# A change to a kernel

A Trainium2 kernel in raw Bass. Each change is traced through the code before it is run; then its result is given, and at the end why.

## The inputs

From the reference program:

~~~python
D_MODEL = 1024
BATCH = 1
SEQ = 128
DEPTH = 2
DEC_BATCH = 1
DEC_SEQ = 256
PAST_LEN = 128
GRID_W = 64
CHUNK = 128
QBLOCK = 128
WINDOW = 128
ROPE_THETA = 10000.0
EPS = 1e-6
NEG_INF = -1e30
A_WIDTH = 512
A_GROUPS = 4
A_GDIM = A_WIDTH // A_GROUPS
B_HEADS = 8
B_KV_HEADS = 2
B_GROUP = B_HEADS // B_KV_HEADS
B_HEAD_DIM = 64
B_WIDTH = B_HEADS * B_HEAD_DIM
B_SCALE = B_HEAD_DIM ** -0.5
EVEN_IN = 2 * A_WIDTH + B_WIDTH + 2 * B_KV_HEADS * B_HEAD_DIM
EVEN_SPLIT = (A_WIDTH, 2 * A_WIDTH, 2 * A_WIDTH + B_WIDTH, 2 * A_WIDTH + B_WIDTH + B_KV_HEADS * B_HEAD_DIM)
C_HEADS = 16
C_Q_LORA = 384
C_KV_LORA = 256
C_NOPE = 64
C_ROPE = 32
C_QK = C_NOPE + C_ROPE
C_V = 64
C_SCALE = C_QK ** -0.5
ODD_IN = C_Q_LORA + C_KV_LORA + C_ROPE
N_GROUPS = 4
EXPERTS_PER_GROUP = 8
N_EXPERTS = N_GROUPS * EXPERTS_PER_GROUP
TOP_K = 2
D_EXPERT = 256
kernel_name = "hybrid_diffusion_prefix_trunk_step"
f32 = jnp.float32
~~~

The reference program's inputs, by name, type and shape:

~~~text
x_prompt: float32 [1, 128, 1024]
x_sample: float32 [1, 256, 1024]
cache_l0_k: float32 [1, 128, 2, 64]
cache_l0_v: float32 [1, 128, 2, 64]
cache_l1_ckv: float32 [1, 128, 256]
cache_l1_kpe: float32 [1, 128, 32]
c: float32 [1, 1024]
c_ctx: float32 [1024]
l0_g_norm1: float32 [1024]
l0_g_norm2: float32 [1024]
l0_w_ada: float32 [1024, 6144]
l0_b_ada: float32 [6144]
l0_w_in: float32 [1024, 1792]
l0_g_vnorm: float32 [512]
l0_w_s: float32 [4, 128, 128]
l0_b_s: float32 [4, 128]
l0_g_q: float32 [64]
l0_g_k: float32 [64]
l0_sink: float32 [8]
l0_w_o: float32 [1024, 1024]
l0_w_rg: float32 [1024, 4]
l0_b_rg: float32 [4]
l0_w_re: float32 [1024, 32]
l0_b_re: float32 [32]
l0_w1: float32 [32, 1024, 256]
l0_w3: float32 [32, 1024, 256]
l0_w2: float32 [32, 256, 1024]
l1_g_norm1: float32 [1024]
l1_g_norm2: float32 [1024]
l1_w_ada: float32 [1024, 6144]
l1_b_ada: float32 [6144]
l1_w_in: float32 [1024, 672]
l1_g_qa: float32 [384]
l1_w_uq: float32 [384, 1536]
l1_g_kva: float32 [256]
l1_w_ukv: float32 [256, 2048]
l1_g_q: float32 [96]
l1_g_k: float32 [96]
l1_w_o: float32 [1024, 1024]
l1_w_rg: float32 [1024, 4]
l1_b_rg: float32 [4]
l1_w_re: float32 [1024, 32]
l1_b_re: float32 [32]
l1_w1: float32 [32, 1024, 256]
l1_w3: float32 [32, 1024, 256]
l1_w2: float32 [32, 256, 1024]
~~~

## The kernel

This version passes the check below. Parts that the changes do not touch are left out, as marked.

~~~python
import math
from contextlib import ExitStack
import numpy as np
import concourse.bass as bass
from concourse import mybir
P = 128
D = 1024
KD = D // P
NT = 3
N_LAYERS = 2
EPS = 1e-6
NEG = -1e30
# ... lines 13 to 20 left out
QK = 96
# ... lines 22 to 77 left out
    both = np.stack([x["c_ctx"].reshape(P, KD), x["c"].reshape(P, KD)], 1).reshape(P, 2 * KD)
# ... lines 79 to 124 left out
SEMS = """cond_in x_in con_in late_in rows_in ov_turns_sp ov_turns_act v_out cache_in ring_full0 ring_full1 ring_full2 ring_full3 ring_full4 ring_full5
# ... lines 126 to 131 left out
 q_roots e_act e_dve kqT_in_psum kqT_act kqT_dve exp1_ready probs1_ready prompt_y prompt_x ada_full0 ada_full1 ada_used
# ... lines 133 to 137 left out
def trunk(nc, A, O, Y, M, H):
# ... lines 139 to 141 left out
    with ctx:
        S = {name: ctx.enter_context(nc.semaphore(name)) for name in SEMS}
# ... lines 144 to 163 left out
        W = sb("scratch", 10 * D)
# ... lines 165 to 173 left out
        ps = ctx.enter_context(nc.psum_tensor("psum", [P, 8, 512], f32))
# ... lines 175 to 193 left out
        hT = view(W, 0, NT, KD, P)
        h3 = view(W, 3 * D, NT, D)
# ... lines 196 to 226 left out
        def catT_of(n):
            return view(W, 6144 + n % 2 * D, KD, P)
        def tmp_of(n):
            return view(W, 8192 if n < 3 else 5120, D)
        hp = view(W, 0, NT, KD, P)
        h2T = view(W, 3072, 2, KD, P)
        rows = view(W, 3072, 2, NT, 2 * SLOTS)
        silu = W[64:128, 4480:4736]
        hh = W[:, 4736:4992]
        hhT = view(W, 5120, 2, 2, SLOTS)
        ysb = view(W, 5376, 2, 512)
        def pair(t, k):
            return view(W, 6144 + (2 * t + k) * D, D) if t < 2 else view(AB, (2 + k) * D, D)
        slotm = view(W, 6400, NT, NB)
        RB = 8704
        picks = view(W, RB, (NT + 1) * NE)
        gexp = view(W, RB + 128, NT, NG)
        e21 = view(W, RB + 140, NT)
        xT = view(W, 6656, 2, KD, 2 * SLOTS)
        xg = view(AB, 0, 2, D)
        xT_over = view(AB, 2048, KD, SLOTS)
        rows_over = view(AB, 2560, NT, SLOTS)
        y_over = view(AB, 2752, 512)
        H_BANK = ((2, 0, 4), (2, 6, 4))
        LOGITS_BANK = (6, 0)
        def h_bank(stage, t):
            return H_BANK[stage // 2][t] if stage % 2 else 2 * t
        def cond_of(t):
            return 0 if t == 0 else 1
        MIX0 = [(t, i) for t in range(NT) for i in range(4)]
        def batches(l):
            return [(n, t, i) for n, (t, i) in enumerate(MIX0)]
        ATT1 = [("prompt", q, 0) for q in range(4)] + [("sample", i, t) for i in range(KD) for t in (1, 2)]
        UNITS = [("kv", 0), ("q", 0), ("kv", 3), ("kv", 1), ("q", 1), ("kv", 2), ("q", 2)]
        UNITS = [(kind, t, hb) for kind, t in UNITS for hb in range(2)]
        C_ORDER = (0, 1, 3, 2)
        KEY_AT = {3: 0, 1: 1, 2: 2, 0: 3}
# ... lines 264 to 269 stand in the diff
        def four(tile):
            return tile.rearrange("p (b h) c -> p b h c", b=2)
        def shift(l, c, k):
            return modT[:, l, (k % 4) * 8 + (k // 4) * 2 + c:(k % 4) * 8 + (k // 4) * 2 + c + 1]
        def scale(l, c, k):
            return modT[:, l, (k % 4) * 8 + (2 + k // 4) * 2 + c:(k % 4) * 8 + (2 + k // 4) * 2 + c + 1]
        block = ctx.enter_context(nc.Block())
        @block.sync
        def _(sp):
            def taken(l, q, n):
                if q == HEAD:
                    sp.wait_ge(S["ov_passed"], l + 1)
                else:
                    e = q if q < HEAD else q - 1
                    sp.wait_ge(S["up_done" if n < 2 else "down_done"], l * NE + e + 1)
            def free(unit):
                last = unit - RING
                if last >= U_MOE[0] and last < U_WIN1:
                    q, n = divmod(last - U_MOE[0], 3)
                    taken(0, q, n)
                elif last >= 0:
                    sp.wait_ge(S["units_used"], used(last))
            def load(unit, dst_floats, src, dims=None):
                slot = unit % RING
                free(unit)
                dst = ring[:, slot, 0:dst_floats]
                if dims:
                    dst = dst.rearrange("p (k n) -> p k n", k=dims)
                sp.dma_start(dst, src).then_inc(ring_full[slot], 16)
            def load_ada(l, r):
                rows_by_chunk = A[f"l{l}_w_ada"].rearrange("(p k) n -> k p n", k=KD)
                for k in range(KD):
                    load(U_ADA[l][r] + k, SLOT, rows_by_chunk[k, :, r * SLOT:(r + 1) * SLOT])
            def load_wo(l):
                for k in range(4):
                    load(U_WO[l] + k, 2 * D,
                         A[f"l{l}_w_o"][2 * k * P:(2 * k + 2) * P, :].rearrange("(k p) n -> p k n", p=P), 2)
            def load_expert(l, e, g, n):
                slot = (S_MOE[l] + 3 * g + n) % RING
                w = A[f"l{l}_{('w1', 'w3', 'w2')[n]}"]
                if n < 2:
                    src = w[bass.ds(e, 1)].rearrange("e (p k) f -> p (e k f)", k=KD)
                    dst = ring[:, slot, :]
                else:
                    src = w[bass.ds(e, 1)].rearrange("e (k p) d -> p (e k) d", p=P)
                    dst = ring[:, slot, :].rearrange("p (k d) -> p k d", k=2)
                return sp.dma_start(dst, src)
            def block_of(e):
                return e // 2 + e % 2 * PAIRS
            def load_experts(l):
# ... lines 320 to 324 left out
                for u, n in first:
                    unit = U_MOE[l] + 3 * u + n
                    if l and u == 0 and n == 0:
                        sp.wait_ge(S["scores_in_psum"], len(MIX0) + len(ATT1))
# ... lines 329 to 376 left out
            for dst, src in late_loads:
                sp.dma_start(dst, src).then_inc(S["late_in"], 16)
# ... lines 379 to 399 left out
            for k in range(KD):
# ... lines 401 to 403 left out
                if k == 1:
                    sp.wait_ge(S["kqT_in_psum"], len(UNITS))
# ... lines 406 to 410 left out
        def _(pe):
# ... lines 412 to 428 left out
            def transpose_modulation(l, bank):
                pe.wait_ge(S["m_ready"], 3 * l + 1)
                for k in range(4):
                    last = nc.tensor.transpose(ps[:, bank, k * P:(k + 1) * P], m0[:, k * P:(k + 1) * P], ident)
                last.then_inc(S["modT_in_psum"], 1)
            def transpose_h(stage, src, t):
                pe.wait_ge(S["h_ready"], 3 * stage + t + 1)
                for k in range(KD):
                    chunk = src[:, t, k, :] if stage % 2 else src[:, t, k * P:(k + 1) * P]
                    last = nc.tensor.transpose(ps[:, h_bank(stage, t) + k // 4, k % 4 * P:(k % 4 + 1) * P], chunk, ident)
                last.then_inc(S["hT_in_psum"], 1)
# ... lines 440 to 506 left out
            def out_projection(n):
                base = 4 + 2 * (n % 2)
# ... lines 509 to 514 left out
                for k in range(KD):
                    arrived(U_WO[0] + k // 2)
                    for hf in range(2):
                        last = nc.tensor.matmul(ps[:, base + hf, :], catT_of(n)[:, k, :],
# ... lines 519 to 567 left out
            def experts(l):
                base = l * NE
# ... lines 570 to 573 left out
                def step(e, u, g, i, pair=None, ahead=True):
                    par = u % 2
                    pe.wait_ge(S["xT_ready"], e + (base + 2 - par))
# ... lines 577 to 588 left out
                def down_step(e, u, g, i):
                    pe.wait_ge(S["hhT_ready"], e + (base + 1))
                    filled(g, 2, i)
                    pe.wait_ge(S["y_evac"], e + (base + 1))
                    down(u % 2, slot(g, 2)).then_inc(S["down_done"], 1)
                def rest(e):
                    pe.wait_ge(S["hh_ready"], e + (base + 1))
# ... lines 596 to 667 left out
            for t in range(NT):
                transpose_h(0, h3, t)
# ... lines 670 to 676 left out
            def project0(first, width, columns, signal):
                for k in range(KD):
# ... lines 679 to 682 left out
                    for t in range(NT):
                        for n, (c0, c1) in enumerate(columns):
                            at = k % 2 * width
                            last = nc.tensor.matmul(ps[:, 2 * t + n, 0:c1 - c0], hT[:, t, k, :],
# ... lines 687 to 697 left out
            pe.wait_ge(S["ws_ready"], 1)
            nc.tensor.transpose(ps[:, 6, 0:P], kc[:, :], ident).then_inc(S["kc_in_psum"], 1)
            pe.wait_ge(S["gelu_done"], 1)
            project0(U_WIN_QK, QKV, ((0, 512), (512, QKV)), None)
            pe.wait_ge(S["kc_ready"], 1)
            for t in range(NT):
                pe.wait_ge(S["v_ready"], t + 1)
                if t:
                    pe.wait_ge(S["a_ready"], t)
                for g in range(A_GROUPS):
                    last = nc.tensor.matmul(ps[:, 6, g * P:(g + 1) * P], wsT[:, g, :],
                                            va[:, t, g * P:(g + 1) * P], start=True, stop=True)
                last.then_inc(S["mixed_in_psum"], 1)
                for n in range(2 * KD + 2 * t, 2 * KD + 2 * t + 2):
                    ada_unit(0, n)
            for t in range(NT):
                if t == 0:
                    ada_unit(0, 3 * KD - 2)
                    ada_unit(0, 3 * KD - 1)
                pe.wait_ge(S["qk_ready"], t + 1)
                pe.wait_ge(S["z_act_done"], t + 1)
                for i in range(5):
                    out = ps[:, 2 * t, i * P:(i + 1) * P] if i < 4 else ps[:, 2 * t + 1, 0:P]
                    last = nc.tensor.transpose(out, qk[:, i * P:(i + 1) * P], ident)
                last.then_inc(S["qkT_in_psum"], 1)
            pe.wait_ge(S["qkT_ready"], 3)
            pe.wait_ge(S["a_ready"], 3)
            attention(0, batches(0), lambda n: [ada_unit(1, 2 * n), ada_unit(1, 2 * n + 1)] if n < KD else None)
            transpose_cat(0)
            transpose_cat(1)
            out_projection(0)
            transpose_cat(2)
            out_projection(1)
            transpose_h(1, hp, 0)
            out_projection(2)
            transpose_h(1, hp, 1)
# ... lines 734 to 742 stand in the diff
                        last = nc.tensor.matmul(ps[:, 2 * t + n, 0:c1 - c0], hT[:, t, k, :],
                                                ring[:, (U_WIN1 + u) % RING, c * ODD_IN + c0:c * ODD_IN + c1],
                                                start=k == 0, stop=k == KD - 1)
                    if t == 2 and k in (2, 5, 7):
                        last.then_inc(S["units_used"], 1)
                if t < 2:
                    last.then_inc(S["z1_in_psum"], 1)
            def transpose_c(t):
                n = C_ORDER.index(t)
                if t < 3:
                    pe.wait_ge(S["c_raw_act"], t + 1)
                    pe.wait_ge(S["c_raw_dve"], t + 1)
                else:
                    pe.wait_ge(S["cache_in"], 32)
                if n:
                    pe.wait_ge(S["cT_act"], c_count(C_ORDER[n - 1], (3,)))
                    pe.wait_ge(S["cT_dve"], n)
                else:
                    pe.wait_ge(S["y_evac"], NE + 2)
                if t < 3:
                    for k in range(3):
                        nc.tensor.transpose(ps[:, 6, k * P:(k + 1) * P], cqw[:, t, k * P:(k + 1) * P], ident)
                for k in range(2):
                    last = nc.tensor.transpose(ps[:, 7, k * P:(k + 1) * P], ckvw[:, t, k * P:(k + 1) * P], ident)
                last.then_inc(S["cT_in_psum"], 1)
            def expand(n):
                kind, t, hb = UNITS[n]
                p = n % 3
                if n < 3:
                    pe.wait_ge(S["c_read"], n + 1)
                    pe.wait_ge(S["c_raw_dve"], n + 1)
                pe.wait_ge(S["cT_dve"], c_count(t))
                if kind == "kv":
                    for k in range(2):
                        arrived(U_UKV + k)
                        for q in range(2):
                            at = hb * 1024 + q * 512
                            last = nc.tensor.matmul(ps[:, 2 * p + q, :], ckvT[:, t, k, :],
                                                    ring[:, (U_UKV + k) % RING, at:at + 512],
                                                    start=k == 0, stop=k == 1)
                else:
                    pe.wait_ge(S["cT_act"], c_count(t, (3,)))
                    for k in range(3):
                        arrived(U_UQ + k)
                        for q in range(2):
                            at = hb * 768 + q * 384
                            last = nc.tensor.matmul(ps[:, 2 * p + q, 0:384], cqT[:, t, k, :],
                                                    ring[:, (U_UQ + k) % RING, at:at + 384],
                                                    start=k == 0, stop=k == 2)
                last.then_inc(S["e_in_psum"], 1)
            def transpose_heads(n):
                pe.wait_ge(S["e_act"], n + 1)
                pe.wait_ge(S["e_squares"], n + 1)
                pe.wait_ge(S["e_dve"], n + 1)
                if n:
                    pe.wait_ge(S["kqT_act"], n)
                    pe.wait_ge(S["kqT_dve"], n)
                else:
                    pe.wait_ge(S["cT_act"], NT)
                    pe.wait_ge(S["cT_dve"], 4)
                for h in range(HALF):
                    last = nc.tensor.transpose(ps[0:QK, 6 + h // 4, h % 4 * P:(h % 4 + 1) * P], kw[:, n % 3, h, :], ident)
                    if n + 3 == len(UNITS) and h == 0:
                        last.then_inc(S["units_used"], 5)
# ... lines 807 to 814 stand in the diff
                        last = nc.tensor.matmul(ps[:, base, h * P:(h + 1) * P], qT1[0:QK, 0, 4 * i + h, :],
                                                kT1[0:QK, 4 * i + h, 3, :], start=True, stop=True)
                else:
                    for h in range(2):
                        last = nc.tensor.matmul(ps[:, base + h, 0:384], qT1[0:QK, t, 2 * i + h, :],
                                                kT1[0:QK, 2 * i + h, 0:3, :], start=True, stop=True)
                last.then_inc(S["scores_in_psum"], 1)
            def transpose_probs1(n):
                kind, i, t = ATT1[n]
                pe.wait_ge(S["probs1_ready"], n + 1)
                pe.wait_ge(S["pT_act"], len(MIX0) + n)
                pe.wait_ge(S["pT_dve"], len(MIX0) + n)
                for c in range(4 if kind == "prompt" else 6):
                    src = c if kind == "prompt" else c % 2 * 3 + c // 2
                    last = nc.tensor.transpose(ps[:, 4 + c // 4, c % 4 * P:(c % 4 + 1) * P],
                                               probs1[:, n % 2, src * P:(src + 1) * P], ident)
                last.then_inc(S["pT_in_psum"], 1)
            def weighted_values1(n):
                kind, i, t = ATT1[n]
                pe.wait_ge(S["pT_act"], len(MIX0) + n + 1)
                pe.wait_ge(S["pT_dve"], len(MIX0) + n + 1)
                pe.wait_ge(S["att_ready"], len(MIX0) + n)
                if kind == "prompt":
                    for h in range(4):
                        last = nc.tensor.matmul(ps[64 * (h % 2):64 * (h % 2) + 64, 6, h // 2 * P:(h // 2 + 1) * P],
                                                v1[:, 3, 4 * i + h, :], pT1[:, n % 2, h * P:(h + 1) * P], start=True, stop=True)
                else:
                    for c in range(3):
                        for h in range(2):
                            last = nc.tensor.matmul(ps[64 * h:64 * h + 64, 6, 0:P], v1[:, c, 2 * i + h, :],
                                                    pT1[:, n % 2, (2 * c + h) * P:(2 * c + h + 1) * P],
                                                    start=c == 0, stop=c == 2)
                last.then_inc(S["att_in_psum"], 1)
            def ada_last(k):
                pe.wait_ge(S[f"ada_full{k % 2}"], 16 * (k // 2 + 1))
                for j in range(4):
                    last = nc.tensor.matmul(ps[32 * j:32 * j + 32, 7, :], scT[:, k, :],
                                            ring[:, (U_UKV + k % 2) % RING, j * 512:(j + 1) * 512],
                                            start=k == 0, stop=k == KD - 1)
                last.then_inc(S["ada_used"], 1)
            def project_prompt(hf, ks):
                if ks[0] == 0:
                    if hf:
                        pe.wait_ge(S["prompt_x"], 1)
                    else:
                        pe.wait_ge(S["m_ready"], 6)
                        pe.wait_ge(S["att_ready"], len(MIX0) + 4)
                for k in ks:
                    arrived(U_WO[1] + k // 2)
                    last = nc.tensor.matmul(ps[:, 7, :], catT1[:, k, 0, :],
                                            ring[:, (U_WO[1] + k // 2) % RING,
                                                 k % 2 * D + hf * 512:k % 2 * D + (hf + 1) * 512],
                                            start=k == 0, stop=k == KD - 1)
                if ks[-1] == KD - 1:
                    last.then_inc(S["prompt_y"], 1)
            def between1(n):
                if n < KD:
                    ada_last(n)
                elif n < 2 * KD:
                    project_prompt((n - KD) // 4, (2 * (n % 4), 2 * (n % 4) + 1))
            def project_sample(t):
                pe.wait_ge(S["att_ready"], len(MIX0) + len(ATT1) - 2 + t)
                for k in range(KD):
                    for hf in range(2):
                        last = nc.tensor.matmul(ps[:, 4 * (t - 1) + hf, :], catT1[:, k, t, :],
                                                ring[:, (U_WO[1] + k // 2) % RING,
                                                     k % 2 * D + hf * 512:k % 2 * D + (hf + 1) * 512],
                                                start=k == 0, stop=k == KD - 1)
                    if t == 2 and k % 2:
# ... lines 884 to 889 stand in the diff
            project1(2)
            transpose_c(1)
            transpose_c(3)
            expand(0)
            transpose_c(2)
            expand(1)
# ... lines 896 to 907 stand in the diff
                if n:
                    weighted_values1(n - 1)
            weighted_values1(len(ATT1) - 1)
            project_sample(1)
            transpose_h(3, hp, 0)
            project_sample(2)
            transpose_h(3, hp, 1)
            router(1)
            experts(1)
        @block.scalar
        def _(act):
            chain = [0]
            def link(ins):
                chain[0] += 1
                ins.then_inc(S["act_chain"], 1)
                act.wait_ge(S["act_chain"], chain[0])
            act.dma_start(x[:, 0, :], A["x_prompt"].rearrange("a s d -> (a s) d")).then_inc(S["x_in"], 16)
            act.dma_start(x[:, 1:3, :], A["x_sample"].rearrange("a (t s) d -> s (a t) d", t=2)).then_inc(S["x_in"], 16)
            act.dma_start(con[:, :], A["shape_constants"]).then_inc(S["con_in"], 16)
            act.wait_ge(S["cond_in"], 16)
            act.wait_ge(S["tiles_cleared"], 1)
            nc.scalar.activation(scT[:, :, 0:2], cT[:, :, :].rearrange("p c k -> p k c"), ACT.Silu)\
                .then_inc(S["cond_ready"], 1)
            def rms(stage, tiles=range(NT)):
                if stage:
                    nc.scalar.activation(warm[:, :], eps[:, :], ACT.Sqrt)
                for t in tiles:
                    if stage:
                        act.wait_ge(S["x_updated"], 3 * stage + t - 2)
                    squares = view(W, t * D, D) if stage % 2 else h3[:, t, :]
                    link(nc.scalar.activation(squares, x[:, t, :], ACT.Square, accum_out=ss[:, t:t + 1]))
                    nc.scalar.activation(ss[:, 4 + t:5 + t], ss[:, t:t + 1], ACT.Sqrt, bias=eps[:, :],
                                         scale=1.0 / D).then_inc(S["rms_ready"], 1)
            def evac_h(stage, dst, t):
                act.wait_ge(S["hT_in_psum"], 3 * stage + t + 1)
                if stage % 2 and t == 2:
                    act.wait_ge(S["logits_in_psum"], 3 * (stage // 2) + 1)
                if stage == 2:
                    for k in range(4):
                        last = nc.scalar.activation(dst[:, t, k, :], ps[:, 2 * t, k * P:(k + 1) * P], ACT.Identity,
                                                    bias=shift(1, cond_of(t), k), scale=scale(1, cond_of(t), k))
                    last.then_inc(S["hT_act"], 1)
                    return
                nc.scalar.copy(dst[:, t % 2 if stage % 2 else t, 0:4, :],
                               ps[:, h_bank(stage, t), :].rearrange("p (k q) -> p k q", k=4)).then_inc(S["hT_act"], 1)
# ... lines 953 to 995 left out
            def experts(l):
                base = l * NE
                def gate(e, u):
                    act.wait_ge(S["up_done"], e + (base + 1))
                    nc.scalar.activation(silu, ps[0:64, 2 + u % 2, 0:DE], ACT.Silu).then_inc(S["silu_ready"], 1)
                def evac_hh(e, u):
                    act.wait_ge(S["hhT_in_psum"], e + (base + 1))
# ... lines 1003 to 1005 left out
                def take_out(e, u, i):
                    par = u % 2
                    act.wait_ge(S["down_done"], e + (base + 1))
                    if u >= 2 or not isinstance(i, int) or i > 0:
                        act.wait_ge(S[f"y_out{par}"], i * 32 + 16 * (base // 2 + u // 2))
# ... lines 1011 to 1074 left out
            for t in range(NT):
                evac_h(0, hT, t)
            act.wait_ge(S["hT_dve"], NT)
            act.wait_ge(S["mod_ready"], 1)
            for k in range(1, KD, 2):
                nc.scalar.activation(hT[:, 0, k, :], hT[:, 0, k, :], ACT.Identity, bias=shift(0, 0, k), scale=scale(0, 0, k))
                nc.scalar.activation(hT[:, 1:3, k, :], hT[:, 1:3, k, :], ACT.Identity, bias=shift(0, 1, k),
# ... lines 1082 to 1117 left out
            evac_h(1, h2T, 0)
            rms(1, (1,))
            evac_h(1, h2T, 1)
            rms(1, (2,))
            evac_h(1, h2T, 2)
# ... lines 1123 to 1127 left out
            def read_c(t):
                if t < 2:
                    act.wait_ge(S["z1_in_psum"], t + 1)
                else:
                    act.wait_ge(S["units_used"], used(U_WIN1 + 2))
                nc.scalar.copy(cqw[:, t, :], ps[:, 2 * t, 0:Q_LORA]).then_inc(S["c_raw_act"], 1)
                link(nc.scalar.activation(junk, ps[:, 2 * t, 0:Q_LORA], ACT.Square,
                                          scale=Q_LORA ** -0.5, accum_out=s1[:, t:t + 1]))
                act.wait_ge(S["c_raw_dve"], t + 1)
                link(nc.scalar.activation(junk[:, 0:KV_LORA], ckvw[:, t, 0:KV_LORA], ACT.Square,
                                          scale=KV_LORA ** -0.5, accum_out=s1[:, 3 + t:4 + t]))
                nc.scalar.activation(junk[:, 0:ROPE], ckvw[:, t, KV_LORA:], ACT.Square,
                                     scale=QK ** -0.5, accum_out=s1[:, 6 + t:7 + t]).then_inc(S["c_read"], 1)
                act.wait_ge(S["c_read"], t + 1)
# ... lines 1142 to 1147 left out
            def unit(n):
                kind, t, hb = UNITS[n]
                parts = head_parts(kind, n % 3)
                act.wait_ge(S["e_in_psum"], n + 1)
                if n >= 2:
                    act.wait_ge(S["e_sums"], n - 1)
                if kind == "kv":
                    nc.scalar.activation(view(sq1[:, n % 2, :], 0, 2, 4, NOPE), parts[:, :, :, 0:NOPE], ACT.Square, scale=QK ** -0.5)\
                        .then_inc(S["e_squares"], 1)
                    nc.scalar.activation(four(v1[:, KEY_AT[t], hb * HALF:(hb + 1) * HALF, :]), parts[:, :, :, NOPE:], ACT.Identity,
                                         scale=s1[:, 17 + t:18 + t]).then_inc(S["e_act"], 1)
                    act.wait_ge(S["e_sums"], n + 1)
                    at = 24 + n % 2 * 8
                    nc.scalar.activation(s1[:, at + 16:at + 24], s1[:, at:at + 8], ACT.Sqrt, bias=eps[:, :])\
                        .then_inc(S["e_roots"], 1)
                else:
                    nc.scalar.copy(four(kw[:, n % 3, :, :]), parts).then_inc(S["e_act"], 1)
                    nc.scalar.activation(view(sq1[:, n % 2, :], 0, 2, 4, QK), parts, ACT.Square, scale=QK ** -0.5)\
                        .then_inc(S["e_squares"], 1)
                    if hb == 1:
                        act.wait_ge(S["e_sums"], n + 1)
                        nc.scalar.activation(s1[:, 136 + 16 * t:152 + 16 * t], s1[:, 88 + 16 * t:104 + 16 * t], ACT.Sqrt,
                                             bias=s1[:, 10 + t:11 + t]).then_inc(S["q_roots"], 1)
            def evac_heads(n):
                kind, t, hb = UNITS[n]
                act.wait_ge(S["kqT_in_psum"], n + 1)
                src = ps[0:QK, 6, :].rearrange("p (h q) -> p h q", h=4)
                if kind == "kv":
                    nc.scalar.activation(kT1[0:QK, hb * HALF:hb * HALF + 4, KEY_AT[t], :], src, ACT.Identity,
                                         scale=gcol[0:QK, :]).then_inc(S["kqT_act"], 1)
                else:
                    nc.scalar.copy(qT1[0:QK, t, hb * HALF:hb * HALF + 4, :], src).then_inc(S["kqT_act"], 1)
            def exps1(n):
                kind, i, t = ATT1[n]
                act.wait_ge(S["max_ready"], len(MIX0) + n + 1)
                if n >= 2:
                    act.wait_ge(S["pT_in_psum"], len(MIX0) + n - 1)
# ... lines 1185 to 1191 stand in the diff
                last.then_inc(S["exp1_ready"], 1)
            def evac_pT1(n):
                act.wait_ge(S["pT_in_psum"], len(MIX0) + n + 1)
                if n >= 2:
                    act.wait_ge(S["att_in_psum"], len(MIX0) + n - 1)
                nc.scalar.copy(pT1[:, n % 2, 0:512], ps[:, 4, :]).then_inc(S["pT_act"], 1)
# ... lines 1198 to 1209 stand in the diff
                                      scale=QK ** -0.5, accum_out=s1[:, 9:10]))
            read_c(2)
            act.wait_ge(S["c_scales"], 1)
            link(nc.scalar.activation(s1[:, 17:20], s1[:, 13:16], ACT.Sqrt))
            act.sem_inc(S["c_roots"], 1)
            evac_c(2)
            act.dma_start(O[5].rearrange("a s d -> (a s) d"), ckvw[:, 0, KV_LORA:]).then_inc(S["v_out"], 16)
            for n in range(len(UNITS)):
                unit(n)
                if n:
                    evac_heads(n - 1)
            evac_heads(len(UNITS) - 1)
            exps1(0)
            for n in range(len(ATT1)):
                if n + 1 < len(ATT1):
                    exps1(n + 1)
                evac_pT1(n)
            rms(3, (0, 1))
            evac_h(3, h2T, 0)
            evac_h(3, h2T, 1)
            rms(3, (2,))
            evac_h(3, h2T, 2)
            router(1)
            experts(1)
            act.wait_ge(S["x_updated"], 12)
            act.dma_start(O[0].rearrange("a s d -> (a s) d"), x[:, 0, :]).then_inc(S["out_done"], 16)
            act.dma_start(O[1].rearrange("a (t s) d -> s (a t) d", t=2), x[:, 1:3, :]).then_inc(S["out_done"], 16)
            act.wait_ge(S["out_done"], 2 * 16)
            act.wait_ge(S["k_out"], 16)
            act.wait_ge(S["l1_out"], 16)
            act.wait_ge(S["v_out"], 32)
        @block.vector
        def _(dve):
            V = nc.vector
            chain = [0]
            def link(ins):
                chain[0] += 1
# ... lines 1247 to 1264 left out
            def modulation_columns(l, bank):
# ... lines 1266 to 1268 left out
                link(V.tensor_tensor(both, ps[:, bank, :].rearrange("p (k j c) -> p k j c", k=4, j=4)[:, :, :, 0:2],
# ... lines 1270 to 1273 left out
            def norm(stage, t):
# ... lines 1275 to 1277 left out
                if not second:
                    V.tensor_scalar(h3[:, t, :], x[:, t, :], ss[:, 8 + t:9 + t], None, ALU.mult).then_inc(S["h_ready"], 1)
# ... lines 1280 to 1290 left out
            def evac_h(stage, dst, t):
                dve.wait_ge(S["hT_in_psum"], 3 * stage + t + 1)
                if stage % 2 and t == 2:
                    dve.wait_ge(S["logits_in_psum"], 3 * (stage // 2) + 1)
                if stage == 2:
                    for k in range(4, KD):
                        last = V.tensor_scalar(dst[:, t, k, :], ps[:, 2 * t + 1, (k - 4) * P:(k - 3) * P],
                                               scale(1, cond_of(t), k), shift(1, cond_of(t), k), ALU.mult, ALU.add)
                    last.then_inc(S["hT_dve"], 1)
                    return
                V.tensor_copy(dst[:, t % 2 if stage % 2 else t, 4:8, :],
                              ps[:, h_bank(stage, t) + 1, :].rearrange("p (k q) -> p k q", k=4)).then_inc(S["hT_dve"], 1)
# ... lines 1303 to 1356 left out
            def residual(n, t, last_of_layer):
# ... lines 1358 to 1364 left out
                base = 4 + 2 * (n % 2)
                tmp = tmp_of(n)
                link(V.tensor_tensor(tmp, ps[:, base:base + 2, :].rearrange("p b n -> p (b n)"),
# ... lines 1368 to 1370 left out
            def first_max(src, first, key, top, mask, n):
                link(V.tensor_reduce(top, src, AX, ALU.max))
                link(V.tensor_tensor(key, src, over(top, 2, [P, NT, n]), ALU.is_equal))
# ... lines 1374 to 1438 left out
            def route_blocks(l):
# ... lines 1440 to 1451 left out
                for n in range(5):
                    src = scan[n % 2]
                    link(V.tensor_tensor(scan[(n + 1) % 2][:, 16:], src[:, 16:], src[:, 16 - 2 ** n:16 + NE - 2 ** n], ALU.add))
# ... lines 1455 to 1493 left out
            def experts(l):
                base = l * NE
# ... lines 1496 to 1504 left out
                def product(e, u):
                    dve.wait_ge(S["silu_ready"], e + (base + 1))
                    V.tensor_tensor(hh[64:128, :], silu, ps[64:128, 2 + u % 2, 0:DE], ALU.mult)\
                        .then_inc(S["hh_ready"], 1)
                def ahead(e, j, u):
# ... lines 1510 to 1512 left out
                    else:
                        for half in range(2):
                            take_rows(half, (u // 2 + 1) % 2, e + (base + 2 + half))
                link(V.memset(hh[0:64, :], 0.0))
                take_rows(0, 0, base + 1)
                take_tokens(1, 1)
                take_rows(1, 0, base + 2)
# ... lines 1520 to 1536 left out
                for e in range(4 * LOOPED, NE):
# ... lines 1538 to 1546 left out
                    elif j + 1 < PAIRS:
                        for half in range(2):
                            take_rows(half, (j + 1) % 2, e + (base + 2 + half))
# ... lines 1550 to 1596 left out
            for t in range(NT):
                evac_h(0, hT, t)
# ... lines 1599 to 1602 left out
            for k in range(0, KD, 2):
                V.tensor_scalar(hT[:, 0, k, :], hT[:, 0, k, :], scale(0, 0, k), shift(0, 0, k), ALU.mult, ALU.add)
                V.tensor_scalar(hT[:, 1:3, k, :], hT[:, 1:3, k, :], scale(0, 1, k), shift(0, 1, k), ALU.mult, ALU.add)\
# ... lines 1606 to 1664 left out
            evac_h(1, h2T, 0)
            norm(1, 1)
            evac_h(1, h2T, 1)
            residual(2, 2, 0)
            norm(1, 2)
            evac_h(1, h2T, 2)
# ... lines 1671 to 1684 left out
            def read_c(t):
                if t < 2:
                    dve.wait_ge(S["z1_in_psum"], t + 1)
                else:
                    dve.wait_ge(S["units_used"], used(U_WIN1 + 2))
                if t == 0:
                    dve.wait_ge(S["cache_in"], 32)
                V.tensor_copy(ckvw[:, t, :], ps[:, 2 * t + 1, 0:KV_LORA + ROPE]).then_inc(S["c_raw_dve"], 1)
# ... lines 1693 to 1710 left out
            def unit(n):
                kind, t, hb = UNITS[n]
# ... lines 1713 to 1715 left out
                if kind == "kv":
# ... lines 1717 to 1719 left out
                    V.tensor_scalar(s1[:, at:at + 8], s1[:, at:at + 8], s1[:, 13 + t:14 + t], s1[:, 6 + t:7 + t], ALU.mult, ALU.add)\
                        .then_inc(S["e_sums"], 1)
                    if n:
                        evac_heads(n - 1)
                    rn, rk = s1[:, 56 + n % 2 * 8:64 + n % 2 * 8], s1[:, 72 + n % 2 * 8:80 + n % 2 * 8]
                    dve.wait_ge(S["e_roots"], 1 + sum(1 for u in UNITS[:n] if u[0] == "kv"))
                    link(V.reciprocal(rn, s1[:, at + 16:at + 24]))
                    link(V.tensor_scalar(rk, rn, s1[:, 17 + t:18 + t], None, ALU.mult))
                    V.tensor_tensor(four(mine[:, :, 0:NOPE]), parts[:, :, :, 0:NOPE],
                                    rk.rearrange("p (b h) -> p b h", b=2).unsqueeze(3).to_broadcast([P, 2, 4, NOPE]), ALU.mult)
                    V.tensor_tensor(mine[:, :, NOPE:], over(kr[:, t, :], 1, [P, HALF, ROPE]),
                                    over(rn, 2, [P, HALF, ROPE]), ALU.mult).then_inc(S["e_dve"], 1)
                    return
                dve.wait_ge(S["e_act"], n + 1)
                dve.wait_ge(S["e_dve"], n)
                rot = mine[:, :, NOPE:]
                if t == 0:
                    V.tensor_tensor(rot, rot, over(gqr, 1, [P, HALF, ROPE]), ALU.mult).then_inc(S["e_dve"], 1)
                else:
                    for m in range(2):
                        last = V.tensor_tensor(rt1[:, :, m::2], rot[:, :, 1 - m::2],
                                               over(rq[:, t - 1, ROPE + m::2], 1, [P, HALF, ROPE // 2]), ALU.mult)
                    link(last)
                    link(V.tensor_tensor(rot, rot, over(rq[:, t - 1, 0:ROPE], 1, [P, HALF, ROPE]), ALU.mult))
                    V.tensor_tensor(rot, rot, rt1, ALU.add).then_inc(S["e_dve"], 1)
                if n:
                    evac_heads(n - 1)
                dve.wait_ge(S["e_squares"], n + 1)
                V.tensor_reduce(s1[:, 88 + 16 * t + 8 * hb:96 + 16 * t + 8 * hb], sums, AX, ALU.add).then_inc(S["e_sums"], 1)
            def evac_heads(n):
                kind, t, hb = UNITS[n]
                dve.wait_ge(S["kqT_in_psum"], n + 1)
                src = ps[0:QK, 7, :].rearrange("p (h q) -> p h q", h=4)
                heads = slice(hb * HALF + 4, hb * HALF + 8)
                if kind == "kv":
                    V.tensor_scalar(kT1[0:QK, heads, KEY_AT[t], :], src, gcol[0:QK, :], None, ALU.mult).then_inc(S["kqT_dve"], 1)
                else:
# ... lines 1757 to 1763 stand in the diff
                link(V.tensor_reduce(st[:, n % 4, 0:heads], s, AX, ALU.max))
                fq = 136 + 16 * t + heads * i
                V.scalar_tensor_tensor(out=st[:, n % 4, 4:4 + heads], in0=st[:, n % 4, 0:heads], scalar=-1.0,
                                       in1=s1[:, fq:fq + heads], op0=ALU.mult, op1=ALU.mult).then_inc(S["max_ready"], 1)
            def normalize1(n):
                kind, i, t = ATT1[n]
                heads, width = (4, P) if kind == "prompt" else (2, 384)
                dve.wait_ge(S["exp1_ready"], n + 1)
                link(V.reciprocal(st[:, n % 4, 12:12 + heads], st[:, n % 4, 8:8 + heads]))
                for h in range(heads):
                    part = probs1[:, n % 2, h * width:(h + 1) * width]
                    last = V.tensor_scalar(part, part, st[:, n % 4, 12 + h:13 + h], None, ALU.mult)
                last.then_inc(S["probs1_ready"], 1)
            def evac_pT1(n):
                dve.wait_ge(S["pT_in_psum"], len(MIX0) + n + 1)
                if n >= 2:
                    dve.wait_ge(S["att_in_psum"], len(MIX0) + n - 1)
                if ATT1[n][0] == "prompt":
                    dve.sem_inc(S["pT_dve"], 1)
                else:
                    V.tensor_copy(pT1[:, n % 2, 512:768], ps[:, 5, 0:2 * P]).then_inc(S["pT_dve"], 1)
            def evac_out1(n):
                kind, i, t = ATT1[n]
                dve.wait_ge(S["att_in_psum"], len(MIX0) + n + 1)
                if kind == "prompt":
                    V.tensor_copy(catT1[:, 2 * i:2 * i + 2, 0, :], ps[:, 6, 0:2 * P].rearrange("p (k q) -> p k q", k=2))\
                        .then_inc(S["att_ready"], 1)
                else:
                    V.tensor_copy(catT1[:, i, t, :], ps[:, 6, 0:P]).then_inc(S["att_ready"], 1)
            def residual_prompt(hf):
                dve.wait_ge(S["prompt_y"], hf + 1)
                dve.wait_ge(S["g1_in"], 64)
                part = slice(hf * 512, (hf + 1) * 512)
                link(V.tensor_tensor(half1, ps[:, 7, :], G[:, 0, part], ALU.mult))
                done, count = (S["x_updated"], 7) if hf else (S["prompt_x"], 1)
                V.tensor_tensor(x[:, 0, part], x[:, 0, part], half1, ALU.add).then_inc(done, 1)
                dve.wait_ge(done, count)
            def residual_sample(t):
                if t == 1:
                    dve.wait_ge(S["y_in_psum"], 3)
                else:
                    dve.wait_ge(S["units_used"], used(U_WO[1] + 3))
                tmp = view(W, 8192, D)
                link(V.tensor_tensor(tmp, ps[:, 4 * t - 4:4 * t - 2, :].rearrange("p b n -> p (b n)"), G[:, 1, :], ALU.mult))
                V.tensor_tensor(x[:, t, :], x[:, t, :], tmp, ALU.add).then_inc(S["x_updated"], 1)
                dve.wait_ge(S["x_updated"], 7 + t)
            norm(2, 0)
# ... lines 1811 to 1823 stand in the diff
            dve.wait_ge(S["c_read"], NT)
            link(V.tensor_scalar(s1[:, 10:13], s1[:, 0:3], EPS, EPS * EPS, ALU.mult, ALU.add))
            link(V.tensor_scalar(s1[:, 13:16], s1[:, 3:6], EPS, None, ALU.add))
            V.reciprocal(s1[:, 13:16], s1[:, 13:16]).then_inc(S["c_scales"], 1)
            rope_keys()
            evac_c(2)
            dve.wait_ge(S["c_roots"], 1)
            V.scalar_tensor_tensor(out=ckvo, in0=ckvw[:, 0, 0:KV_LORA], scalar=s1[:, 17:18], in1=gkva,
                                   op0=ALU.mult, op1=ALU.mult).then_inc(S["kv_out"], 1)
            for n in range(len(UNITS)):
                unit(n)
            evac_heads(len(UNITS) - 1)
            dve.wait_ge(S["q_roots"], NT)
            link(V.reciprocal(s1[:, 136:184], s1[:, 136:184]))
            link(V.tensor_scalar(s1[:, 136:184], s1[:, 136:184], QK ** -0.5, None, ALU.mult))
            maxima1(0)
            for n in range(len(ATT1)):
                normalize1(n)
                if n + 1 < len(ATT1):
                    maxima1(n + 1)
                evac_pT1(n)
                if n:
                    evac_out1(n - 1)
                if n == KD - 1:
                    modulation(1, 2)
                if n in (KD + 3, KD + 7):
                    residual_prompt(n // 4 - 2)
            evac_out1(len(ATT1) - 1)
            norm(3, 0)
            residual_sample(1)
            evac_h(3, h2T, 0)
            norm(3, 1)
            evac_h(3, h2T, 1)
            residual_sample(2)
            norm(3, 2)
            evac_h(3, h2T, 2)
            router(1)
# ... lines 1861 to 1864 left out
        def _(pool):
# ... lines 1866 to 1887 left out
            for l in range(N_LAYERS):
# ... lines 1889 to 1905 left out
                pool.wait_ge(S["att_ready"], len(MIX0) if l == 0 else len(MIX0) + len(ATT1))
# ... lines 1907 to 1959 left out
~~~

## The check

Each version is built for the chip and then run in the instruction-level simulator with its race detector on. The run must end, and the outputs must be finite and agree with the reference within bounds. A version can fail by a data race, a semaphore race, a deadlock, NaN or inf, wrong values, a read of memory that it has not written, or a refusal by the build. The simulator fills memory that was never written with NaN and refuses most reads of bytes that still belong to an earlier tile.

## Change 1, to the kernel above

~~~diff
--- before.py
+++ after.py
@@ -264,6 +264,8 @@
         def c_count(t, skip=()):
             n = C_ORDER.index(t)
             return sum(1 for u in C_ORDER[:n + 1] if u not in skip)
+        def score_bank(n):
+            return 4 + n if n < 2 else 2 * (n % 2)
         def head_parts(kind, p):
             width = 2 * NOPE if kind == "kv" else QK
             return ps[:, 2 * p:2 * p + 2, 0:4 * width].rearrange("p b (h c) -> p b h c", c=width)
@@ -734,9 +736,10 @@
             router(0)
             experts(0)
             def project1(t):
-                transpose_h(2, h3, t)
                 wait_hT(2, t + 1)
                 for k in range(KD):
+                    if k == 6 and t < 2:
+                        transpose_h(2, h3, t + 1)
                     u, c = divmod(k, 3)
                     arrived(U_WIN1 + u)
                     for n, (c0, c1) in enumerate(((0, Q_LORA), (Q_LORA, ODD_IN))):
@@ -807,8 +810,8 @@
                 last.then_inc(S["kqT_in_psum"], 1)
             def scores1(n):
                 kind, i, t = ATT1[n]
-                base = 2 * (n % 2)
-                if n >= 2:
+                base = score_bank(n)
+                if n >= 4:
                     pe.wait_ge(S["exp1_ready"], n - 1)
                 if kind == "prompt":
                     for h in range(4):
@@ -884,6 +887,7 @@
                         last.then_inc(S["units_used"], 1)
                 if t == 1:
                     last.then_inc(S["y_in_psum"], 1)
+            transpose_h(2, h3, 0)
             project1(0)
             project1(1)
             transpose_c(0)
@@ -896,12 +900,14 @@
             for n in range(len(UNITS)):
                 if n + 2 < len(UNITS):
                     expand(n + 2)
+                if n >= len(UNITS) - 2:
+                    scores1(n + 2 - len(UNITS))
                 transpose_heads(n)
+            scores1(2)
             pe.wait_ge(S["kqT_act"], len(UNITS))
             pe.wait_ge(S["kqT_dve"], len(UNITS))
-            scores1(0)
             for n in range(len(ATT1)):
-                if n + 1 < len(ATT1):
+                if 3 <= n + 1 < len(ATT1):
                     scores1(n + 1)
                 between1(n)
                 transpose_probs1(n)
@@ -1185,7 +1191,8 @@
                 heads, width, bank = (4, P, P) if kind == "prompt" else (2, 384, 512)
                 for h in range(heads):
                     fq = 136 + 16 * t + heads * i + h
-                    src = ps[:, 2 * (n % 2):2 * (n % 2) + 2, :].rearrange("p b n -> p (b n)")[:, h * bank:h * bank + width]
+                    bk = score_bank(n) + h * bank // 512
+                    src = ps[:, bk, h * bank % 512:h * bank % 512 + width]
                     last = nc.scalar.activation(probs1[:, n % 2, h * width:(h + 1) * width], src, ACT.Exp,
                                                 bias=st[:, n % 4, 4 + h:5 + h], scale=s1[:, fq:fq + 1],
                                                 accum_out=st[:, n % 4, 8 + h:9 + h])
@@ -1198,12 +1205,12 @@
             rms(2, (0,))
             evac_h(2, hT, 0)
             rms(2, (1,))
+            evac_h(2, hT, 1)
             read_c(0)
-            evac_h(2, hT, 1)
             rms(2, (2,))
+            evac_h(2, hT, 2)
             read_c(1)
             evac_c(0)
-            evac_h(2, hT, 2)
             evac_c(1)
             act.wait_ge(S["cache_in"], 32)
             link(nc.scalar.activation(junk[:, 0:ROPE], ckvw[:, 3, KV_LORA:], ACT.Square,
@@ -1757,7 +1764,7 @@
                     V.tensor_copy(qT1[0:QK, t, heads, :], src).then_inc(S["kqT_dve"], 1)
             def maxima1(n):
                 kind, i, t = ATT1[n]
-                base = 2 * (n % 2)
+                base = score_bank(n)
                 heads = 4 if kind == "prompt" else 2
                 s = (ps[:, base, :].rearrange("p (h q) -> p h q", h=4) if kind == "prompt" else ps[:, base:base + 2, 0:384])
                 dve.wait_ge(S["scores_in_psum"], len(MIX0) + n + 1)
@@ -1811,13 +1818,13 @@
             evac_h(2, hT, 0)
             combine(0, 1)
             norm(2, 1)
-            read_c(0)
             evac_h(2, hT, 1)
             combine(0, 2)
+            read_c(0)
             norm(2, 2)
+            evac_h(2, hT, 2)
             read_c(1)
             evac_c(0)
-            evac_h(2, hT, 2)
             read_c(2)
             evac_c(1)
             evac_c(3)
~~~

### Trace

**Step 1. The hunks, in order.**
- `score_bank(n)`: new. It gives PSUM bank 4 for n=0, 5 for n=1, then 0, 2, 0, 2 and so on.
- `project1`: the leading `transpose_h(2, h3, t)` goes, and tile t+1 is transposed at k == 6 for t < 2. Touches banks 2..5, `h_ready`, `hT_in_psum`.
- `scores1`: new base, and the `exp1_ready` wait starts at n >= 4.
- A `transpose_h(2, h3, 0)` now precedes `project1(0)`.
- Head loop: `scores1(0)` and `scores1(1)` enter the last two trips, and `scores1(2)` follows before the `kqT` waits. The main loop starts at score 3.
- `exps1`: the source is addressed by bank `bk`.
- ACT: `evac_h(2, hT, 1)` before `read_c(0)`, `evac_h(2, hT, 2)` before `read_c(1)`.
- `maxima1`: new base.
- DVE: `read_c(0)` after `combine(0, 2)`, `evac_h(2, hT, 2)` before `read_c(1)`.

**Step 2. Do transposes inside an open accumulation group damage it?**
For `project1(0)` the open groups lie in banks 0 and 1. `h_bank(2, 1)` is 2, so the transposes write banks 2 and 3. For t=1 the groups lie in banks 2 and 3 and the transposes go to 4 and 5. The Trainium skill's PSUM page says a `first_mm` write clears bits only in its own bank and quadrants, so the sums of k=0..5 survive. The name `last` inside `transpose_h` is local, so `z1_in_psum` still hangs on the k=7 matmul.

**Step 3. Are banks 2..5 free at the earlier point?**
Transposes for t=1 wait `h_ready` >= 8, and for t=2 they wait 9. Those come from `norm(2, t)`, behind `combine(0, t)` on DVE. One difference exists: the t=2 transposes used to follow `transpose_c(0)`, with its `y_evac` >= NE + 2, and now precede it. Could an expert evacuation still be reading bank 4 or 5? The combine needs the outputs of the experts, which leave PSUM before they can be combined; the combine's own lines are left out. Tiles 0 and 1 already relied on `h_ready` alone before `transpose_c(0)` in either order, and printed `transpose_c` writes only 6 and 7, so its wait guards those banks.
The matmuls of project t overwrite banks 2t and 2t+1 only after `wait_hT(2, t + 1)`.

**Step 4. Deadlock in the new layer-1 front?**
PE: T0, project 0 k=0..5, T1 (`h_ready` 8), k=6,7, z1=1, then project 1 k=0..5, T2 (`h_ready` 9), k=6,7, z1=2, `transpose_c(0)`, project 2.
DVE: evac 0, combine 1, norm 1 (`h_ready` 8), evac 1 (`hT_in_psum` 8), combine 2, read_c 0 (z1 >= 1, `cache_in` 32), norm 2 (9), evac 2, read_c 1 (z1 >= 2), evac_c 0, read_c 2.
ACT: rms 0, evac 0, rms 1, evac 1, read_c 0 (z1 >= 1, `c_raw_dve` >= 1), rms 2 (`x_updated` 6), evac 2, read_c 1, evac_c 0.
Norm 1 needs ACT's rms 1, which sits before evac 1. Norm 2 needs rms 2, which sits behind ACT read_c 0. That needs DVE read_c 0, which needs z1=1, which needs T1 and `hT` of tile 0 only. No wait looks forward. Project 1's T2 needs `h_ready` 9, and nothing on that route needs z1=2. The order closes without a cycle.

**Step 5. Bank conflicts and buffers there.**
While ACT reads bank 2 and DVE bank 3 for evac 1, PE writes 0 and 1. While they read 4 and 5, PE writes 2 and 3. read_c 0 reads 0 and 1, whose next writer is `expand(0)`, waiting `c_read` >= 1 and `c_raw_dve` >= 1. `hT` spans W floats 0..3071 and `h3` 3072..6143, so early evacuation of tile 2 does not touch a source still to be transposed. The placement of `cqw`, `ckvw` and `junk` is left out. Their first writes come no earlier relative to the combines than before: z1=1 now implies `h_ready` 8 as well, and the DVE write of `ckvw` follows `combine(0, 2)`.

**Step 6. How many units, and who held bank 4?**
A list of seven would place `scores1(0)` on top of unit 5 in banks 4 and 5, still unread. The second assignment, `for hb in range(2)`, doubles it to 14. The early trips are then n=12 and n=13. Banks by n % 3: unit 11 in 4,5; unit 12 in 0,1; unit 13 in 2,3. `transpose_heads(11)`, ahead of `scores1(0)` on PE, waited `e_act`, `e_squares` and `e_dve` >= 12. Unit 11 is ("kv", 2, 1), whose squares, V scaling and key product are exactly the PSUM reads those three cover. Banks 4 and 5 are free at n=12 and n=13.

**Step 7. Are the operands of the early scores written?**
`scores1(0)` takes heads 0..3 of `qT1[.., 0]` and of `kT1` at key place 3, which `KEY_AT` gives to t=0. Those are units 2 and 0, ACT half. `scores1(1)` takes heads 4..7, DVE half. `transpose_heads(11)` waited `kqT_act` and `kqT_dve` >= 11, so units 0..10 are evacuated. `scores1(2)` and `scores1(3)` use heads 8..15, units 1 and 3. All are covered. The first sample score, n=4, is issued after the waits for 14.

**Step 8. Scores 2, 3, 4 and 5 without or with the wait.**
Score 2 goes to bank 0, last held by unit 12; `transpose_heads(13)` has waited `e_act` and `e_squares` >= 14. A q unit is read from PSUM in the printed lines only by the two ACT instructions. Score 3 goes to bank 2 and unit 13 is covered alike. Score 4 takes banks 0 and 1 and waits `exp1_ready` >= 3, that is exps 0..2. Score 5 waits 4, score 19 waits 18. DVE's maxima reads are finished too, since each exp waits `max_ready`.

**Step 9. Probability transposes share banks 4 and 5 with scores 0 and 1.**
`transpose_probs1(0)` writes bank 4 after `probs1_ready` >= 1, which follows `exp1_ready` 1 and `maxima1(0)`. Score 1 may still be read in bank 5, but prompt batches transpose only c=0..3, all in bank 4. Bank 5 is first written at n=4, after `probs1_ready` 5. No collision arises.

**Step 10. Addressing and start of the softmax.**
Prompt: `h * 128 // 512` is 0 and the column is h*128. Sample: bank advances by h, column 0, width 384. These match `scores1` and `maxima1`. Does an earlier score let `probs1` be written over live data? `exps1(0)` needs `maxima1(0)`, which DVE reaches only after `evac_heads(13)` with `kqT_in_psum` 14. `ada_last(0)` in bank 7 still follows the `kqT_dve` wait.

**Step 11. Deadlock in attention?**
Score 4, in PE trip 3, needs exp 2, which needs maxima 2 (after normalize 1) and `pT_in_psum` of batch 0. Both belong to earlier PE trips. The total of `scores_in_psum` is unchanged, so the SP wait still ends.

**Step 12. Weighing.**
No fault was found. The riskiest new access is `scores1(0)` writing bank 4 in trip 12; it is closed by the `e_act`, `e_squares` and `e_dve` waits in `transpose_heads(11)`. Some doubt stays with left-out buffer placements. The forecast is that the version passes.

Verdict before the run: it passes the check (chance of passing: 88 in 100).

### Result

The version passed the check. It also gave the right result on a Trainium2 chip.

## Why change 1 passed

A near version failed with a data race:

~~~text
PsumBankConflict: PSUM bank conflict (core 0): DVE READ(psum) and the earlier PE WRITE(psum) both use PSUM bank 7, partitions 0-31, and nothing orders them: the earlier instruction is PE instruction #1797 and engine DVE is only synchronized with PE instructions through #1796.
Prior Instruction I-2845 :  PE Matmult wait:S[ada_full0]>=16 out=[dt.float32@psum_set+3584:[[4096, 32], [1, 512]]] in=[dt.float32@ring_set+2048:[[24576, 128], [1, 512]], dt.float32@scT_set:[[256, 128], [1, 32]]] start_tensor_calc=True stop_tensor_calc=False tile_size=(128, 32) tile_position=(0, 0) 
[cut]
~~~

From that version to this one:

~~~diff
--- before.py
+++ after.py
@@ -812,7 +812,4 @@
                 kind, i, t = ATT1[n]
                 base = score_bank(n)
-                if n == 4:
-                    pe.wait_ge(S["kqT_act"], len(UNITS))
-                    pe.wait_ge(S["kqT_dve"], len(UNITS))
                 if n >= 4:
                     pe.wait_ge(S["exp1_ready"], n - 1)
@@ -907,6 +904,9 @@
                     scores1(n + 2 - len(UNITS))
                 transpose_heads(n)
+            scores1(2)
+            pe.wait_ge(S["kqT_act"], len(UNITS))
+            pe.wait_ge(S["kqT_dve"], len(UNITS))
             for n in range(len(ATT1)):
-                if 2 <= n + 1 < len(ATT1):
+                if 3 <= n + 1 < len(ATT1):
                     scores1(n + 1)
                 between1(n)
~~~

The weakest place is the join between the head loop and the attention loop. `transpose_heads(13)` puts four heads in bank 7, and DVE's `evac_heads(13)` reads them there. The first PE instruction of `between1(0)` is a matmul of `ada_last(0)`, which overwrites bank 7 and itself waits only for `ada_full0`. What keeps it right is `pe.wait_ge(S["kqT_dve"], len(UNITS))`, in front of the loop: it requires all 14 DVE evacuations. `transpose_heads(13)` itself had required only 13.

The near version had that wait inside `scores1` under `if n == 4`. Score 4 is issued in trip 3, after `ada_last(0)`. Its message names a matmul waiting `S[ada_full0]>=16` with output at offset 3584, which is 7 * 512, bank 7, against a DVE read. DVE was synchronized only through #1796, one before #1797. The read is likely `evac_heads(13)`; the message does not print it.

The deciding rule is in the PSUM skill page and the message: two engines may not touch one bank and quadrant unordered. Scores 0 and 1 avoid this by using banks 4 and 5, released by the `e_act`, `e_squares` and `e_dve` waits at 12; score 2 uses bank 0, released by the waits at 14 in `transpose_heads(13)`. Other schedules: not run.

The trace in hindsight. The forecast was right. Steps 6 to 8 decided it for the moved scores: 14 units, unit 11 in banks 4 and 5, waits at 12 before `scores1(0)`. The hazard that the near run exposes was closed by one sentence in step 10, that `ada_last(0)` "still follows the `kqT_dve` wait"; step 12 ranked another access as riskiest. Steps 3, 5 and 10 leaned on left-out lines: the combine, the placement of `cqw`, `ckvw` and `junk`, and that of `probs1`. The pass reports no race there in the simulator; the chip result shows right values in that run only.

To carry over. When work is hoisted over a wait, or the wait is moved into a later call, list every instruction that the wait guarded, including unrelated writers of the same PSUM bank such as `ada_last(0)`, and check that each still comes after it or is covered by other waits, as scores 0 to 2 are here.
